# Bidirectional state-space layer with gated convolution branch and output norm

A Trainium2 kernel in Tile, and a series of changes to it. Each change is traced through the code, then its result is given.

The kernel normalises and modulates eight 128-channel tiles of the input, splits them into high and low fp32r parts, and forms each projection from three matmuls per contraction step in `mm3`. While `late.fir` is open, `toeplitz` builds the state-space factors in 16 steps, with `bbar` called on every fourth, and `taps` computes the depthwise convolution. A later block runs the state-space part for 32 pairs of groups, using `tensor_tensor_scan`, and stores its output in `y_d`. The closing loop multiplies 16 row tiles by `w_out`, adds the residual and normalises. Data dependencies and slot releases are tracked automatically, and explicit order edges are added by `dv`, `chain`, `inorder` and `behind`.

## The inputs

The reference program's inputs, by name, type and shape:

~~~text
x: float32 [1, 2048, 1024]
c: float32 [1, 1024]
ctx: float32 [1, 256, 1024]
c_ctx: float32 [1024]
norm_g: float32 [1, 1024]
w_ada: float32 [1, 1024, 3072]
b_ada: float32 [1, 3072]
w_in: float32 [1, 1024, 5120]
conv_dw: float32 [1, 31, 1024]
conv_db: float32 [1, 1024]
conv_ln_g: float32 [1, 1024]
conv_ln_b: float32 [1, 1024]
ssm_a_re: float32 [1, 2, 64, 64]
ssm_a_im: float32 [1, 2, 64, 64]
ssm_log_dt: float32 [1, 2, 64]
ssm_b_re: float32 [1, 2, 64, 64, 16]
ssm_b_im: float32 [1, 2, 64, 64, 16]
ssm_c_re: float32 [1, 2, 64, 16, 64]
ssm_c_im: float32 [1, 2, 64, 16, 64]
ssm_d: float32 [1, 1024]
ssm_glu_w: float32 [1, 1024, 1024]
ssm_glu_b: float32 [1, 1024]
w_out: float32 [1, 2048, 1024]
final_g: float32 [1024]
~~~

## The kernel

This version passes the check below. Parts that the changes do not touch are left out, as marked.

~~~python
import math
from contextlib import ExitStack
import concourse.bass as bass
import concourse.tile as tile
from concourse import mybir
F32 = mybir.dt.float32
F32R = mybir.dt.float32r
I32 = mybir.dt.int32
AF = mybir.ActivationFunctionType
ALU = mybir.AluOpType
MUL, ADD, SUB = ALU.mult, ALU.add, ALU.subtract
P = 128
D = 1024
SEQ = 2048
CTX = 256
T = 8
NC_ = SEQ // T
NX = CTX // T
NCOL = NC_ + NX
KT = D // P
NB = SEQ // 512
GR = 64
GH = 16
TAPS = 31
PAD = TAPS // 2
GRIDW = 64
ROWS = SEQ // GRIDW
EPS = 1e-6
LN_QUARTER = ((), (0, 5, 8, 10), (0, 4, 7, 9), (0, 4, 7, 9))
H_LAST = (0, 2, 1, 3)
EARLY = 5
U_BEHIND = (1, 2, 4, 5, 6)
RATE = 4.8
GATES_AHEAD = 2
X_AT = (0, 3, 7, 9)
SQ_H = (0, 1)
MAGIC = 12582912.0
TWO_PI = 2.0 * math.pi
S_C, S_NG, S_BA, S_DW, S_DB, S_LG, S_LB, S_GB, S_D = 0, 16, 24, 48, 296, 304, 312, 320, 328
S_W = 344
C_ID, C_INV, C_POS, C_MASK, C_HPI, C_32, C_MAG = 0, 128, 256, 544, 560, 561, 562
C_W = 564
def _rsqrt(nc, pool, v, n, tag):
    it = pool.tile([P, n], I32, tag=f"{tag}i", name=f"{tag}i")
    y = pool.tile([P, n], I32, tag=f"{tag}y", name=f"{tag}y")
    p = pool.tile([P, n], F32, tag=f"{tag}p", name=f"{tag}p")
    nc.vector.tensor_scalar(it, v.bitcast(I32), 1, None, op0=ALU.logical_shift_right)
    nc.vector.tensor_scalar(y, it, -1.0, 1597463007.0, op0=MUL, op1=ADD)
    yf = y.bitcast(F32)
    for _ in range(3):
        nc.vector.scalar_tensor_tensor(p, yf, -0.5, yf, op0=MUL, op1=MUL)
        nc.vector.tensor_tensor(p, p, v, op=MUL)
        nc.vector.scalar_tensor_tensor(yf, p, 1.5, yf, op0=ADD, op1=MUL)
    return yf
class K:
    pass
def build(ctx: ExitStack, tc: tile.TileContext, ins: dict, out: bass.AP):
    nc = tc.nc
    DR = bass.MemoryType.DRAM
    PS = bass.MemoryType.PSUM
    const = ctx.enter_context(tc.tile_pool(name="const", bufs=1))
    dram = ctx.enter_context(tc.tile_pool(name="dram", bufs=1, space=DR))
    wp = ctx.enter_context(tc.tile_pool(name="wp", bufs=2))
    stage = ctx.enter_context(tc.tile_pool(name="stage", bufs=3))
    mm = ctx.enter_context(tc.tile_pool(name="mm", bufs=3, space=PS))
    parstack = ExitStack()
    par = parstack.enter_context(tc.tile_pool(name="par", bufs=1))
    tp = parstack.enter_context(tc.tile_pool(name="toe", bufs=1))
    u_d = [dram.tile([P, SEQ], F32, name=f"u_d{i}") for i in range(KT)]
    uc_d = [dram.tile([P, CTX], F32, name=f"uc_d{i}") for i in range(KT)]
    y_d = [dram.tile([P, SEQ], F32, name=f"y_d{i}") for i in range(KT)]
    sg_d = [dram.tile([P, SEQ], F32, name=f"sg_d{i}") for i in range(KT)]
    cg_d = [dram.tile([P, SEQ], F32, name=f"cg_d{i}") for i in range(KT)]
    cv_d = [dram.tile([P, SEQ], F32, name=f"cv_d{i}") for i in range(KT)]
    toe_d = [dram.tile([P, 240], F32, name=f"toe_d{i}") for i in range(GR // 4)]
    f_d = [dram.tile([P, 2, 4, P], F32, name=f"f_d{i}") for i in range(GR // 4)]
    gate_d = dram.tile([2, D], F32, name="gate_d")
    mix_d = [dram.tile([4, P, 16, P], F32, name=f"mix_d{i}") for i in range(NB)]
    cst = const.tile([P, C_W], F32, name="cst")
    nc.sync.dma_start(cst, ins["consts"])
    sml = const.tile([P, S_W], F32, name="sml")
# ... lines 82 to 87 left out
    lre = par.tile([P, GR, T], F32, name="lre")
    lim = par.tile([P, GR, T], F32, name="lim")
    mag8, frq, frh, frl, kbr, kbi = (par.tile([P, GR], F32, name=n)
                                     for n in ("mag8", "frq", "frh", "frl", "kbr", "kbi"))
    ada = const.tile([P, 16, 2], F32, name="ada")
    ga = const.tile([P, KT, 2], F32, name="ga")
# ... lines 94 to 98 left out
    def mm3(ps, wh, wl, rh, rl, first, end, link=False):
        i = nc.tensor.matmul(ps, wh, rh, start=first, stop=False)
        if (first or link) and last[0] is not None:
            tc.add_manual_dep(i.ins, last[0].ins.name, mybir.DependencyInfo(
                mybir.DependencyClass.NoSync, mybir.DependencyReason.DATA), reason="order")
        nc.tensor.matmul(ps, wh, rl, start=False, stop=False)
        last[0] = nc.tensor.matmul(ps, wl, rh, start=False, stop=end)
    hh, xraw = {}, {}
    vstack, tstack, xstack, hstack, pstack = (ExitStack() for _ in range(5))
    vp = vstack.enter_context(tc.tile_pool(name="vp", bufs=2))
    xbp = xstack.enter_context(tc.tile_pool(name="xb", bufs=2))
    hpool = {}
    for nb in (0, 1, 3):
        hpool[nb] = hstack.enter_context(tc.tile_pool(name=f"h{nb}", bufs=1, side="right"))
    tstack2 = ExitStack()
    gpp = tstack2.enter_context(tc.tile_pool(name="gpp", bufs=1, space=PS))
    nps = pstack.enter_context(tc.tile_pool(name="nps", bufs=2, space=PS))
    order = [None]
    def inorder(i):
        if order[0] is not None:
            tc.add_manual_dep(i.ins, order[0].ins.name, mybir.DependencyInfo(
                mybir.DependencyClass.NoSync, mybir.DependencyReason.DATA), reason="order")
        order[0] = i
    def load_x(nb):
        for k in range(KT):
            if nb == 2:
                xt = hpool[3].tile([P, 512], F32, tag=f"s{k}", name="xt")
            elif k < 7:
                xt = hpool[nb].tile([P, 512], F32, tag=f"s{8 + k}", name="xt")
            else:
                xt = xbp.tile([P, 512], F32, tag="x", bufs=6, name="xt")
            inorder(nc.sync.dma_start(xt, ins["x_t"][k * P:(k + 1) * P, nb * 512:(nb + 1) * 512]))
            xraw[k, nb] = xt
    def diag(rs, nt):
        dg = stage.tile([P, nt, P], F32, tag="sa", name="dg")
        st(dg, ident.unsqueeze(1).to_broadcast([P, nt, P]), float(D), rs.unsqueeze(2).to_broadcast([P, nt, P]),
           op0=MUL, op1=MUL)
        return dg
    def squares(xts, n, nb=None):
        if nb not in (2, 3):
            ss = nps.tile([P, n], F32, tag="ss", bufs=1, name="ss")
        for k in range(KT):
            if nb in SQ_H:
                sq = hpool[nb].tile([P, n], F32, tag=f"s{k}", name="sq")
            elif nb is not None and k == 0:
                sq = stage.tile([P, n], F32, tag="sa", name="sqa")
            else:
                sq = xbp.tile([P, n], F32, tag="sq", name="sq")
# ... lines 147 to 155 left out
        if nb not in (2, 3):
            sc, one = stage.tile([P, n], F32, tag="sa", name="ssc"), cst[:, C_32:C_32 + 1]
            act(sc, ss, AF.Copy)
        return sc, one
    def rms(tag, sums, n):
        nt = n // P
        sc, one = sums
        tm = nps.tile([P, nt], F32, tag="misc", bufs=1, name="sst")
        for i in range(nt):
            nc.tensor.matmul(tm[:, i:i + 1], sc[:, i * P:(i + 1) * P], one, start=True, stop=True)
        v = const.tile([P, nt], F32, tag="nv" + tag, name="nv")
        vs(v, tm, EPS, None, op0=ADD)
        rs = _rsqrt(nc, const, v, nt, "nr" + tag)
        rb = nps.tile([P, n], F32, tag="rb", name="rb")
# ... lines 170 to 173 left out
    def modulate(xts, rb, n, which, part_of):
        for k in range(KT):
            hi, lo = part_of(k)
            sh_ = ada[:, k, which:which + 1]
            st(xts[k], xts[k], ga[:, k, which:which + 1], rb, op0=MUL, op1=MUL)
            act(hi, xts[k], AF.Identity, bias=sh_)
            st(lo, xts[k], sh_, hi.bitcast(F32), op0=ADD, op1=SUB)
    def xs_of(nb):
        return [xraw[k, nb] for k in range(KT)]
    def part_of(nb):
        def f(k):
            hh[k, nb] = (hpool[nb].tile([P, 512], F32R, tag=f"s{2 * k}", name="hi"),
                         hpool[nb].tile([P, 512], F32R, tag=f"s{2 * k + 1}", name="lo"))
            return hh[k, nb]
        return f
    def weights(src, pool=wp, tag=""):
        raw = wp.tile([P, KT, P], F32, tag="wraw", bufs=1, name="wraw")
        nc.sync.dma_start(raw, src)
        return split(raw, pool, tag)
    def split(raw, pool=wp, tag=""):
        hi = pool.tile([P, KT, P], F32R, tag=f"whi{tag}", name="whi")
        lo = pool.tile([P, KT, P], F32R, tag=f"wlo{tag}", name="wlo")
        act(hi, raw, AF.Copy)
        pt(lo, raw, hi.bitcast(F32), op=SUB)
        return hi, lo
    def project(w, rhs, nb, ks=range(KT), ps=None):
        if ps is None:
            ps = mm.tile([P, 512], F32, tag="mm", name="ps")
        for k in ks:
            rh, rl = rhs[k, nb]
            mm3(ps, w[0][:, k], w[1][:, k], rh, rl, k == 0, k == KT - 1, k == ks[0])
        return ps
    def chain(m):
        tc.add_manual_dep(m.ins, last[0].ins.name, mybir.DependencyInfo(
            mybir.DependencyClass.NoSync, mybir.DependencyReason.DATA), reason="order")
    def w_in(ct):
        return weights(ins["w_in"][ct])
    late = K()
    def both(first, held, then):
        yield from first
        while held:
            yield glu(*held.pop())
        yield from then
    dlast = [None]
    def dv(i):
        if dlast[0] is not None:
            tc.add_manual_dep(i.ins, dlast[0].ins.name, mybir.DependencyInfo(
                mybir.DependencyClass.NoSync, mybir.DependencyReason.DATA), reason="order")
        dlast[0] = i
    def conv_tile(ct):
        v = vp.tile([P, SEQ], F32, tag="v", name="v")
        if ct < KT // 2:
            vq = v.rearrange("p (e c a) -> p a e c", e=2, a=T // 2)
            half = [v.rearrange("p (e r m) -> p e r m", e=2, m=GRIDW // 2)[:, e] for e in range(2)]
        else:
            vq = v.rearrange("p (c a e) -> p a e c", e=2, a=T // 2)
            half = [v.rearrange("p (m e w) -> p e m w", e=2, w=GRIDW)[:, e] for e in range(2)]
        return v, vq, half
    def glu_gate(vq, ps, nb):
        act(vq[:, nb], ps.rearrange("p (j c) -> p j c", j=2), AF.Sigmoid)
    def glu(vq, ps, nb):
        return vt(vq[:, nb], ps.rearrange("p (j c) -> p j c", j=2), vq[:, nb], op=MUL)
    def taps(ct, v, half):
        row = ct < KT // 2
        kw = sml[:, S_DW + TAPS * ct:S_DW + TAPS * (ct + 1)]
        M = GRIDW // 2 if row else ROWS // 2
        shp = [P, ROWS, M] if row else [P, M, GRIDW]
        q_shp = [P, ROWS, M + 1] if row else [P, M + 1, GRIDW]
        def at(t_, lo, hi):
            return t_[:, :, lo:hi] if row else t_[:, lo:hi, :]
        S_ = late.fir.tile(shp, F32, tag="S", name="fS")
        p_ = late.fps.tile(shp, F32, tag="P", name="fP")
        q_ = late.fir.tile(q_shp, F32, tag="Q", name="fQ")
        r_ = late.fps.tile(shp, F32, tag="R", name="fR")
# ... lines 248 to 267 left out
        if row:
            y = [v.rearrange("p (a e r b) -> p e r b a", a=T // 2, e=2, r=ROWS)[:, e] for e in range(2)]
            tk = [t_.rearrange("p r (b a) -> p r b a", a=T // 2) for t_ in (p_, r_, S_)]
            qk = [q_[:, :, i:i + M].rearrange("p r (b a) -> p r b a", a=T // 2) for i in range(2)]
        else:
            y = [v.rearrange("p (j m e b) -> p e m b j", j=T, m=M, e=2)[:, e] for e in range(2)]
            tk = [t_.rearrange("p m (b j) -> p m b j", j=T) for t_ in (p_, r_, S_)]
            qk = [q_[:, i:i + M, :].rearrange("p m (b j) -> p m b j", j=T) for i in range(2)]
        yield vt(y[0], tk[0], qk[0], op=ADD)
# ... lines 277 to 279 left out
    def b_load(q):
        bq = late.fir.tile([P, 2, 16, GH], F32, tag="bq", name="bq")
        for i, nm in enumerate(("b_re", "b_im")):
            nc.sync.dma_start(bq[:, i], ins[nm][:, 16 * q:16 * q + 16, :])
        return bq
    def bbar(q, bq):
        g_ = slice(16 * q, 16 * q + 16)
        shp = [P, 16, GH]
        bb = late.fir.tile([P, 33, GH], F32, tag="bb", name="bb")
        tb = stage.tile(shp, F32, tag="sa", name="tb")
        bbr, bbn = bb[:, 0:16], bb[:, 16:32]
        nc.gpsimd.memset(bb[:, 32], 0.0)
        a, b = (t_[:, g_].unsqueeze(2).to_broadcast(shp) for t_ in (br, bi))
        dv(vt(bbr, bq[:, 0], a, op=MUL))
        dv(vt(tb, bq[:, 1], b, op=MUL))
        dv(vt(bbr, bbr, tb, op=SUB))
        dv(vt(bbn, bq[:, 0], b, op=MUL))
        dv(vt(tb, bq[:, 1], a, op=MUL))
        dv(st(bbn, bbn, -1.0, tb, op0=MUL, op1=SUB))
        return bb
    def toeplitz():
        for b4 in range(GR // 4):
            g0 = 4 * b4
            cc = late.fir.tile([P, 2, 4, GH], F32, tag="cc", bufs=2, name="cc")
# ... lines 304 to 308 left out
            for h in range(2):
                ff = tp.tile([P, 2, 2, T, GH], F32, tag="ff", bufs=2, name="ff")
                shp = [P, 2, T, GH]
                g_ = slice(g0 + 2 * h, g0 + 2 * h + 2)
                cr, ci = (cc[:, i, 2 * h:2 * h + 2].unsqueeze(2).to_broadcast(shp) for i in range(2))
                lr_, li_ = (l[:, g_].unsqueeze(3).to_broadcast(shp) for l in (lre, lim))
                for i, (p, q, op) in enumerate(((lr_, li_, SUB), (li_, lr_, ADD))):
                    pp = late.fir.tile(shp, F32, tag="pp", bufs=4, name="pp")
                    pt(ff[:, i], cr, p, op=MUL)
                    pt(pp, ci, q, op=MUL)
                    sums.append((ff[:, i], pp, op))
                fs.append(ff)
            yield
            if b4 % 4 == 0:
                bb = bbar(b4 // 4, bq)
            yield
            for f_, pp, op in sums:
                dv(vt(f_, f_, pp, op=op))
            for h in range(2):
                nc.sync.dma_start(f_d[b4][:, :, 2 * h:2 * h + 2], fs[h].rearrange("p i g j h -> p i g (j h)"))
            yield
            tz = gpp.tile([P, 512], F32, tag="g", name="tz")[:, 0:2 * P].rearrange("p (d q) -> p d q", d=2)
            first = True
            for d in range(2):
                for i in range(2):
                    for pr, par in ((0, 0), (0, 1), (1, 0), (1, 1)):
                        sl = slice(64 * par, 64 * par + 64)
                        q4, n = 2 * pr + par, 16 * i + 4 * (b4 % 4) + 2 * pr + d
                        m = nc.tensor.matmul(tz[32 * q4:32 * q4 + 32, d],
                                             bb[sl, n:n + 2, :].rearrange("p g h -> p (g h)"),
                                             fs[pr][sl, i, d].rearrange("p j h -> p (j h)"),
                                             start=(i == 0), stop=(i == 1), skip_group_check=True)
                        if first:
                            chain(m)
                        first = False
            last[0] = m
            yield
            tzs = late.fir.tile([P, 240], F32, tag="tzs", name="tzs")
# ... lines 347 to 351 left out
    def scan_in(ct, w, nbs):
        for nb in nbs:
            ps = project(w, hh, nb)
            us = stage.tile([P, 512], F32, tag="sa", name="us")
            act(us.rearrange("p (j c) -> p j c", j=2)[:, ::-1], ps.rearrange("p (j c) -> p j c", j=2), AF.Copy)
            nc.sync.dma_start(u_d[ct][:, (NB - 1 - nb) * 512:(NB - nb) * 512], us)
    def scan_in_ctx(ct, w):
        ps = mm.tile([P, CTX], F32, tag="mm", name="psc")
        for k in range(KT):
            mm3(ps, w[0][:, k], w[1][:, k], late.hch[:, k], late.hcl[:, k], k == 0, k == KT - 1)
        us = late.sp.tile([P, CTX], F32, tag="usc", bufs=4, name="usc")
        act(us.rearrange("p (j c) -> p j c", j=T)[:, ::-1], ps.rearrange("p (j c) -> p j c", j=T), AF.Copy)
        nc.sync.dma_start(uc_d[ct], us)
    gates = [(16 + ct, cg_d[ct]) for ct in range(KT)] + [(32 + ct, sg_d[ct]) for ct in range(KT)]
    def gate_tile(w, dst, nbs):
        for nb in nbs:
            ps = project(w, hh, nb)
            gs = stage.tile([P, 512], F32, tag="sa", name="gs")
            act(gs, ps, AF.Silu)
            nc.sync.dma_start(dst[:, nb * 512:(nb + 1) * 512], gs)
    def gate_tiles():
        for ct, dst in gates[:-2]:
            w = w_in(ct)
            for nb in range(NB):
                yield gate_tile(w, dst, (nb,))
        ws = [w_in(ct) for ct, _ in gates[-2:]]
        for nb in H_LAST:
            for w, (_, dst) in zip(ws, gates[-2:]):
                yield gate_tile(w, dst, (nb,))
    with tc.tile_pool(name="wa", bufs=4, side="right") as wap, \
            tc.tile_pool(name="st", bufs=1, side="right") as sp:
        are = sp.tile([P, GR], F32, name="are")
        aim = sp.tile([P, GR], F32, name="aim")
        ldt = sp.tile([P, GR], F32, name="ldt")
# ... lines 386 to 390 left out
        for i in range(4):
            cr = xbp.tile([P, 2, CTX], F32, tag="x", bufs=6, name="cr")
# ... lines 393 to 395 left out
        for h in (1, 0):
            for k in range(KT):
                for c in range(2):
                    wa = hpool[3 if h else 1].tile([P, 512], F32, tag=f"s{2 * k + c}", name="wa")
# ... lines 400 to 403 left out
        for i, ct in enumerate([*range(24, 32), 8, 0, 24]):
            wa = wap.tile([P, KT, P], F32, tag="wa", name="wuc")
# ... lines 406 to 411 left out
        sil = sp.tile([P, KT, 32], F32, name="sil")
# ... lines 413 to 415 left out
        def sm(dt=F32, tag=None):
            cnt[0] += 1
            return sp.tile([P, GR], dt, tag=tag or f"sm{cnt[0]}", name=f"sm{cnt[0]}")
# ... lines 419 to 477 left out
        IH = 1.2734375
        IL = T / TWO_PI - IH
# ... lines 480 to 498 left out
        br = tp.tile([P, GR], F32, name="br")
        bi = tp.tile([P, GR], F32, name="bi")
# ... lines 501 to 503 left out
        nc.vector.reciprocal(den, den)
        vt(br, lr1, are, op=MUL)
        vt(t0, li, aim, op=MUL)
        vt(br, br, t0, op=ADD)
        vt(br, br, den, op=MUL)
        vt(bi, li, are, op=MUL)
        vt(t0, lr1, aim, op=MUL)
        vt(bi, bi, t0, op=SUB)
        vt(bi, bi, den, op=MUL)
        kr, ki = sm(), sm()
        vt(kr, lr, c8, op=MUL)
# ... lines 515 to 518 left out
        vt(ki, ki, t0, op=SUB)
        vt(kbr, kr, br, op=MUL)
        vt(t0, ki, bi, op=MUL)
        vt(kbr, kbr, t0, op=SUB)
        vt(kbi, kr, bi, op=MUL)
        vt(t0, ki, br, op=MUL)
        vt(kbi, kbi, t0, op=ADD)
        rbc = rms("c", squares(cxs, CTX), CTX)
        ba = sml[:, S_BA:S_BA + 16].rearrange("p (i c) -> p i c", c=4)
        for h in (1, 0):
            adps = (nps if h else mm).tile([P, 512], F32, tag="misc" if h else "mm", bufs=1 if h else 3, name="adps")
            for k in range(KT):
                for c in range(2):
                    nc.tensor.matmul(adps[32 * c:32 * c + 32], sil[:, k], was[h, k, c],
                                     start=(k == 0), stop=(k == KT - 1), skip_group_check=True)
            adc = stage.tile([64, 512], F32, tag="sa", name="adc")
            act(adc, adps[0:64], AF.Copy)
            adt = nps.tile([P, 4, 64], F32, tag="misc", bufs=1, name="adt")
# ... lines 537 to 546 left out
        late.hch = vp.tile([P, KT, CTX], F32R, tag="v", name="hch")
        late.hcl = vp.tile([P, KT, CTX], F32R, tag="v", name="hcl")
        modulate(cxs, rbc, CTX, 1, lambda k: (late.hch[:, k], late.hcl[:, k]))
        rbs = {0: rms("x", sums, 512)}
        def ctx_in(cts):
            for ct in cts:
                scan_in_ctx(ct, w0 if ct == 0 else split(uws[ct]))
        def modulated(nb):
            modulate(xs_of(nb), rbs[nb], 512, 0, part_of(nb))
            if nb + 1 < NB:
                rbs[nb + 1] = rms("x", squares(xs_of(nb + 1), 512, nb + 1), 512)
# ... lines 558 to 560 left out
        pw = [tp.tile([P, GR, T], F32, tag="ff", bufs=2, name="pw") for i in range(2)]
        tw = sp.tile([P, GR, 4], F32, name="tw")
# ... lines 563 to 566 left out
        for w in (2, 4):
# ... lines 568 to 572 left out
            st(l2i, xr_, 2.0, xi_, op0=MUL, op1=MUL)
            a = l2r.unsqueeze(2).to_broadcast([P, GR, w])
            b = l2i.unsqueeze(2).to_broadcast([P, GR, w])
            vt(pw[0][:, :, w:2 * w], pw[0][:, :, 0:w], a, op=MUL)
            vt(tw[:, :, 0:w], pw[1][:, :, 0:w], b, op=MUL)
# ... lines 578 to 584 left out
        db = vp.tile([P, 2, KT], F32, tag="db", bufs=1, name="db")
        comb = vp.tile([P, KT, 16], F32, tag="comb", bufs=1, name="comb")
# ... lines 587 to 594 left out
        wu = vp.tile([P, 2, KT, P], F32R, tag="v", name="wu")
        act(wu[:, 0], uws[10], AF.Copy)
        pt(wu[:, 1], uws[10], wu[:, 0].bitcast(F32), op=SUB)
    hpool[2] = hstack.enter_context(tc.tile_pool(name="h2", bufs=1, side="right", reuse_waits="tile"))
    silg = const.tile([P, KT], F32, name="silg")
    act(silg, sml[:, S_C:S_C + 16:2], AF.Silu)
    def gate_rows(k):
        for c in range(2):
            r = 64 * (k % 2) + 32 * c
            wg = stage.tile([P, 512], F32, tag="sa", name="wag")
            nc.sync.dma_start(wg, ins["w_ada"][k * P:(k + 1) * P, 2048 + c * 512:2560 + c * 512])
            nc.tensor.matmul(gps[r:r + 1], silg[:, k:k + 1], wg, start=(k < 2), stop=(k >= KT - 2),
                             skip_group_check=True)
    modulated(2)
    modulated(3)
    gps = gpp.tile([P, 512], F32, tag="g", name="gps")
# ... lines 611 to 617 left out
    def gate_out():
        for i in range(2):
            for c in range(2):
                gr = stage.tile([1, 512], F32, tag="sa", name="gr")
                g_ = act(gr, gps[64 * i + 32 * c:64 * i + 32 * c + 1], AF.Copy)
                tc.add_manual_dep(g_.ins, late.fr.ins.name, mybir.DependencyInfo(
                    mybir.DependencyClass.NoSync, mybir.DependencyReason.DATA), reason="order")
                nc.sync.dma_start(gate_d[i:i + 1, c * 512:(c + 1) * 512], gr)
    xstack.close()
    pstack.close()
    with tstack, tc.tile_pool(name="fir", bufs=1, reuse_waits="tile") as late.fir, \
            tc.tile_pool(name="firps", bufs=1, space=PS, reuse_waits="tile") as late.fps:
# ... lines 630 to 632 left out
        def drain():
            for i in fir[0]:
                dv(i)
# ... lines 636 to 689 left out
    with tc.tile_pool(name="st0", bufs=1, reuse_waits="tile") as s0p, \
            tc.tile_pool(name="ss", bufs=2, reuse_waits="tile") as s2p, tc.tile_pool(name="ss1", bufs=1, reuse_waits="tile") as s1p, \
            tc.tile_pool(name="ssps", bufs=1, space=PS, reuse_waits="tile") as sps:
        G = 2
        NBL = GR // G
        shp = [P, G, T, GH]
        KBs, blk = {}, {}
        def load(b):
            k = blk[b] = K()
            k.U = s2p.tile([P, G, NX + NC_ + NX], F32, tag="U", bufs=3, name="U")
# ... lines 700 to 706 left out
            if b % 2 == 0:
                B_ = [par.tile([P, 4, GH], F32, tag=f"B{i}", name=f"B{i}") for i in range(2)]
# ... lines 709 to 711 left out
        def load_out(b):
            k = blk[b]
            h2 = slice((b % 2) * G, (b % 2) * G + G)
            k.F = s2p.tile([P, 2, G, P], F32, tag="F", name="F")
            nc.sync.dma_start(k.F, f_d[b // 2][:, :, h2])
            k.M = s2p.tile([P, G, P], F32, tag="M", name="M")
            for g in range(G):
                gg = G * b + g
                tv = toe_d[gg // 4][32 * (gg % 4):32 * (gg % 4) + GH]
                nc.sync.dma_start(k.M[:, g], bass.AP(tv.tensor, tv.offset, [[GH, T], [240, GH], [1, P]]))
        def inputs(b):
# ... lines 723 to 725 left out
            if b % 2 == 0:
                B_ = KBs[b // 2]
                KB = KBs[b // 2] = [par.tile([P, 4, GH], F32, tag=f"KB{i}", bufs=2, name=f"KB{i}") for i in range(2)]
                kt = par.tile([P, 4, GH], F32, tag="kt", name="kt")
# ... lines 730 to 737 left out
            KB = KBs[b // 2]
            l = [t_[:, gs_].unsqueeze(3).to_broadcast(shp) for t_ in (lre, lim)]
            a = [t_[:, h2].unsqueeze(2).to_broadcast(shp) for t_ in KB]
            X = tp.tile([P, 2, G, T, GH], F32, tag="ff", bufs=2, name="X")
            X = [X[:, i] for i in range(2)]
            xp = par.tile(shp, F32, tag="xp", name="xp")
# ... lines 744 to 749 left out
            et = mm.tile([P, G, 2, P], F32, tag="mm", name="et")
            for g in range(G):
                for i in range(2):
                    m = nc.tensor.transpose(et[:, g, i], X[i][:, g].rearrange("p j h -> p (j h)"), ident)
                    if g == 0 and i == 0:
                        chain(m)
            last[0] = m
            k = blk[b]
            k.E = tp.tile([P, G, 2, P], F32, tag="ff", bufs=2, name="E")
            late.e = act(k.E, et, AF.Copy)
        def frame(b):
            g0, k = G * b, blk[b]
            sn = k.sn = s2p.tile([P, G, NCOL], F32, tag="sn", name="sn")
            cs = k.cs = s2p.tile([P, G, NCOL], F32, tag="cs", name="cs")
# ... lines 764 to 772 left out
        def chunk_states(b):
            k = blk[b]
            S = sps.tile([P, 3, 512], F32, tag="S", name="S")
# ... lines 776 to 778 left out
            for d in range(2):
                for i in range(2):
                    o = (2 * d + i) * NCOL
                    c0 = 0
                    while c0 < NCOL:
                        c1 = min(NCOL, (o + c0) // 512 * 512 + 512 - o)
                        for g in range(G):
                            h_ = slice(64 * g, 64 * g + 64)
                            first = m is None
                            m = nc.tensor.matmul(Sf[h_, o + c0:o + c1], k.E[:, d, i, h_], seq[g][d][:, c0:c1],
                                                 start=True, stop=True, skip_group_check=True)
                            if first:
                                chain(m)
# ... lines 792 to 795 left out
        def turn_in(b):
            k = blk[b]
            tt = k.tt = [s0p.tile([P, G, NCOL], F32, tag=f"t{i}", name=f"t{i}") for i in range(4)]
            vt(tt[0], k.Sr, k.cs, op=MUL)
            vt(tt[1], k.Si, k.sn, op=MUL)
            vt(tt[2], k.Sr, k.sn, op=MUL)
            vt(tt[3], k.Si, k.cs, op=MUL)
            vt(tt[0], tt[0], tt[1], op=ADD)
            vt(tt[2], tt[2], tt[3], op=SUB)
        def recur(b):
            g0, k, tt = G * b, blk[b], blk[b].tt
            L = NCOL - 1
            for src, dst in ((tt[0], tt[1]), (tt[2], tt[3])):
                for d in range(2):
                    nc.vector.tensor_tensor_scan(dst[:, d, 0:L], mag8[:, g0 + d:g0 + d + 1].to_broadcast([P, L]),
                                                 src[:, d, 0:L], 0.0, op0=MUL, op1=ADD)
            Or, Oi = (tt[i][:, :, NX - 1:NX - 1 + NC_] for i in (1, 3))
            c_, s_ = k.cs[:, :, NX:NCOL], k.sn[:, :, NX:NCOL]
            q0, q1 = tt[0][:, :, 0:NC_], tt[2][:, :, 0:NC_]
            H = k.H = [s1p.tile([P, G, NC_], F32, tag=f"H{i}", name=f"H{i}") for i in range(2)]
            vt(q0, Or, c_, op=MUL)
# ... lines 817 to 821 left out
        def readout(b):
            k = blk.pop(b)
            Y = sps.tile([P, G, 512], F32, tag="Y", name="Y")[:, :, 0:NC_]
            for g in range(G):
                m = nc.tensor.matmul(Y[:, g], k.M[:, g], k.U[:, g, NX:NCOL], start=True, stop=False,
                                     skip_group_check=True)
                if g == 0:
                    chain(m)
            for i in range(2):
                for d in range(2):
                    for g in range(G):
                        h_ = slice(64 * g, 64 * g + 64)
                        hs = k.H[i][h_, d, ::-1] if d else k.H[i][h_, d]
                        m = nc.tensor.matmul(Y[:, g], k.F[h_, i, d], hs, start=False, stop=(i == 1 and d == 1),
                                             skip_group_check=True)
            last[0] = m
            ys = stage.tile([P, G, NC_], F32, tag="sa", name="ys")
            late.ys[b] = act(ys, Y, AF.Copy)
            for g in range(G):
                gg = G * b + g
                r0 = (gg % 8) * GH
                nc.sync.dma_start(y_d[gg // 8][r0:r0 + GH].rearrange("h (j c) -> j h c", j=T), ys[:, g])
        late.ys = {}
        load(0)
        load_out(0)
# ... lines 847 to 872 left out
    rpool = [ystack.enter_context(tc.tile_pool(name=n, bufs=1, side="right", reuse_waits="tile"))
             for n in ("y0", "gw0", "gw1", "y1")]
    mrp = ctx.enter_context(tc.tile_pool(name="mr", bufs=2, reuse_waits="tile"))
    lp = ctx.enter_context(tc.tile_pool(name="lx", bufs=1, reuse_waits="tile"))
    lps = ctx.enter_context(tc.tile_pool(name="lnps", bufs=1, space=PS, reuse_waits="tile"))
    ops = ctx.enter_context(tc.tile_pool(name="ops", bufs=3, space=PS, reuse_waits="tile"))
    gp = ystack.enter_context(tc.tile_pool(name="gl", bufs=2, reuse_waits="tile"))
    yy = {}
    def slot(i, shape, name):
        return [rpool[i // 4].tile(shape, F32R, tag=f"{n}{i}", name=name + n) for n in ("h", "l")]
    def mixed(nb, k):
        return mix_d[nb].rearrange("t p k q -> p t k q")[:, :, k, :]
    def part(hi, lo, raw, src, eng=vt):
        nc.sync.dma_start(raw, src)
        act(hi, raw, AF.Copy)
        eng(lo, raw, hi.bitcast(F32), op=SUB)
    fixed, tail = [False], {}
    def seq(e, i):
        if fixed[0]:
            if e in tail:
                behind(i, tail[e])
            tail[e] = i
        return i
    def behind(i, j):
        tc.add_manual_dep(i.ins, j.ins.name, mybir.DependencyInfo(
            mybir.DependencyClass.NoSync, mybir.DependencyReason.DATA), reason="order")
    def ld(dst, src_):
        return seq("SP", nc.sync.dma_start(dst, src_))
    def ac(*a_, **k_):
        return seq("ACT", act(*a_, **k_))
    def ve(*a_, **k_):
        return seq("DVE", vt(*a_, **k_))
    y2s = {}
    def y_load(nb, p):
        y2 = y2s[nb, p] = mrp.tile([P, 2, 512], F32, tag="mr", name="y2")
        for i in range(2):
            ld(y2[:, i], y_d[2 * p + i][:, nb * 512:(nb + 1) * 512])
    def places(nb, p):
        hi2, lo2 = slot((12 if nb % 2 else 0) + p, [P, 2, 512], "y")
        for i in range(2):
            yy[2 * p + i, nb] = (hi2[:, i], lo2[:, i])
        return hi2, lo2
    def gelu(y_, hi, lo):
        g_ = ac(y_, y_, AF.Gelu_apprx_tanh)
        ac(hi, y_, AF.Copy)
        ve(lo, y_, hi.bitcast(F32), op=SUB)
        return g_
    def activated(nb, p):
        gelu(y2s.pop((nb, p)), *places(nb, p))
    def layer_norm(nb):
        sl = slice(nb * 512, nb * 512 + 512)
        xs = []
        for ct in range(KT):
            if ct % 2 == 0:
                x2 = wp.tile([P, 2, 512], F32, tag="whi" if ct < 4 else "wlo", name="lx")
            ld(x2[:, ct % 2], cv_d[ct][:, sl])
            xs.append(x2[:, ct % 2])
        sm_ = lp.tile([P, 512], F32, tag="ls", name="lsum")
# ... lines 931 to 934 left out
        mu = lps.tile([P, 512], F32, tag="mu", name="mu")
        m = last[0] = chained(nc.tensor.matmul(mu, inv, sm_, start=True, stop=True))
        sq_ = lp.tile([P, 512], F32, tag="ls", name="lsq")
        for ct in range(KT):
# ... lines 939 to 941 left out
            else:
                s_ = stage.tile([P, 512], F32, tag="sa", name="ls")
# ... lines 944 to 946 left out
        va = lps.tile([P, 4], F32, tag="va", name="va")
# ... lines 948 to 952 left out
        vv = const.tile([P, 4], F32, tag="nvx", name="vv")
# ... lines 954 to 956 left out
        def gate(p):
            gt = wp.tile([P, 2, 512], F32, tag="wraw", bufs=1, name="lg")
            for i in range(2):
                ld(gt[:, i], cg_d[2 * p + i][:, sl])
            return gt
        gt = gate(0)
        yield
        rb = lps.tile([P, 512], F32, tag="mu", name="rb")
# ... lines 965 to 984 left out
    def chained(m):
        chain(m)
        return m
    wo, wr = {}, {}
    def w_load(i):
        k = (i + 8) % 16
        wr[i] = wp.tile([P, 1024], F32, tag="whi" if i // 2 % 2 else "wlo", name="wor")
        ld(wr[i], ins["w_out"][k * P:(k + 1) * P, :])
    def w_split(i):
        raw = wr.pop(i)
        hi, lo = wo[(i + 8) % 16] = slot(i, [P, 1024], "wo")
        ac(hi, raw, AF.Copy)
        ve(lo, raw, hi.bitcast(F32), op=SUB)
    def mix_in(t_, hf):
        mr = mrp.tile([P, 8, P], F32, tag="mr", name="mr")
        ld(mr, mix_d[t_ // 4][t_ % 4][:, 8 * hf:8 * hf + 8])
        return mr
    def split_mix(mr, hf):
        mh = lp.tile([P, 8, P], F32R, tag=f"lx{2 * hf + 1}", name="mh")
        ml = lp.tile([P, 8, P], F32R, tag=f"lx{2 * hf}", name="ml")
        ac(mh, mr, AF.Copy)
        ve(ml, mr, mh.bitcast(F32), op=SUB)
        return mh, ml
    gw, lns = [], [layer_norm(nb) for nb in range(NB)]
    gts, yfs = {}, {}
    def gate_in(n):
        gts[n] = gp.tile([P, 512], F32, tag="gg", bufs=3, name="gg")
        ld(gts[n], sg_d[n % KT][:, n // KT * 512:(n // KT + 1) * 512])
    def gate_y(n):
        yf = yfs[n] = gp.tile([P, 512], F32, tag="yf", bufs=3, name="yf")
        hi, lo = yy[n % KT, n // KT]
        ve(yf, hi.bitcast(F32), lo.bitcast(F32), op=ADD)
        ve(yf, yf, gts.pop(n), op=MUL)
    def gated(n, ps):
        nb, ct = n // KT, n % KT
        sg = gp.tile([P, 512], F32, tag="gsg", name="gsg")
        ac(sg, ps, AF.Sigmoid, bias=sml[:, S_GB + ct:S_GB + ct + 1])
        yf = yfs.pop(n)
        ve(yf, yf, sg, op=MUL)
        ld(mixed(nb, KT + ct), yf.rearrange("p (t q) -> p t q", q=P))
    gbc = lp.tile([P, 1024], F32, name="gbc")
    mrs, ms = [None, None], {}
    def bias_in(src_):
        late.row = wp.tile([P, 1024], F32, tag="wraw", bufs=1, name="grow")
        ld(late.row, src_.broadcast_to([P, 1024]))
    def bias_add():
        ve(gbc, gbc, late.row, op=ADD)
    def ln():
        next(lns[0])
# ... lines 1034 to 1058 left out
    raws = [rpool[0].tile([P, 2, 512], F32, tag=f"l{p + 1}", name="yr") for p in range(3)]
    raws.append(wp.tile([P, 2, 512], F32, tag="wraw", bufs=1, name="yr"))
    for k in range(KT - 1):
        nc.sync.dma_start(raws[k // 2][:, k % 2], y_d[k][:, 0:512])
    for p in range(3):
        behind(gelu(raws[p], *places(0, p)), late.ys[NBL - 3] if p else late.e)
    hi2, lo2 = places(0, 3)
    behind(gelu(raws[3][:, 0], hi2[:, 0], lo2[:, 0]), late.ys[NBL - 3])
    for ct in range(KT):
        hi, lo = slot(4 + ct, [P, KT, P], "gw")
        raw = rpool[3].tile([P, KT, P], F32, tag=f"{'hl'[ct % 2]}{12 + ct // 2}", name="gwr")
        part(hi, lo, raw, ins["glu_w"][ct])
        gw.append((hi, lo))
    pss = [(mm if ct < 3 else ops).tile([P, 512], F32, tag="mm", name="ps") for ct in range(EARLY)]
    for ct in range(EARLY):
        project(gw[ct], yy, 0, range(KT - 1), pss[ct])
    nc.sync.dma_start(raws[3][:, 1], y_d[KT - 1][:, 0:512])
    fixed[0] = True
    for n in range(3):
        gate_in(n)
# ... lines 1079 to 1087 left out
    for n in range(NB * KT):
        ct, nb = n % KT, n // KT
        if n < EARLY:
            ps = project(gw[ct], yy, nb, [KT - 1], pss[ct])
        else:
            ps = project(gw[ct], yy, nb, ps=(mm if n % 2 else ops).tile([P, 512], F32, tag="mm", name="ps"))
# ... lines 1094 to 1098 left out
        for f in aside[n]:
            f()
    fixed[0] = False
    ystack.close()
    with tc.tile_pool(name="op", bufs=2, reuse_waits="tile") as op:
        ov = out.rearrange("(c j) d -> j c d", j=T)
        xv = ins["x"].rearrange("(c j) d -> j c d", j=T)
        def row(t_):
            return t_ // 2, slice((t_ % 2) * P, (t_ % 2 + 1) * P)
        def evacuate(i, cs_, ps, xt, sq):
            n = cs_.stop - cs_.start
            tm = stage.tile([P, 512], F32, tag="sa", name="tm")[:, 0:n]
            vt(tm, ps, gbc[:, cs_], op=MUL)
            vt(xt[:, cs_], tm, xt[:, cs_], op=ADD)
            act(tm, xt[:, cs_], AF.Square, accum_out=sq[:, i:i + 1])
        def finish(t_, cols, xt, sq):
            for i in range(2, len(cols)):
                vt(sq[:, 0:1], sq[:, 0:1], sq[:, i - 1:i], op=ADD)
            vt(sq[:, 0:1], sq[:, 0:1], sq[:, len(cols) - 1:len(cols)], op=ADD)
            vs(sq[:, 0:1], sq[:, 0:1], 1.0 / D, EPS, op0=MUL, op1=ADD)
            rs = _rsqrt(nc, op, sq[:, 0:1], 1, "ors")
            if t_ < 15:
                st(xt, xt, rs, fg, op0=MUL, op1=MUL)
                nc.sync.dma_start(ov[row(t_)[0], row(t_)[1], :], xt)
                return
            act(xt[:, 0:512], late.gx[:, 0:512], AF.Identity, scale=rs)
            vs(xt[:, 512:1024], late.gx[:, 512:1024], rs, None, op0=MUL)
            nc.scalar.dma_start(ov[row(t_)[0], row(t_)[1], 0:512], xt[:, 0:512])
            nc.sync.dma_start(ov[row(t_)[0], row(t_)[1], 512:1024], xt[:, 512:1024])
        fg = op.tile([P, 1024], F32, bufs=1, name="fg")
        nc.sync.dma_start(fg, ins["final_g"].broadcast_to([P, 1024]))
        for t_ in range(16):
            pool = mm if t_ % 2 == 0 else ops
            cols = [slice(0, 512), slice(512, 1024)] if t_ < 15 else [slice(0, 512), slice(512, 768), slice(768, 1024)]
            pss = [pool.tile([P, 512], F32, tag="mm", name="pso")[:, 0:c.stop - c.start] for c in cols]
            xt = op.tile([P, 1024], F32, tag="ox", name="ox")
            nc.sync.dma_start(xt, xv[row(t_)[0], row(t_)[1], :])
            sq = op.tile([P, 3], F32, tag="osq", name="osq")
            parts = {}
            def product(k8, i):
                mh, ml = parts[k8]
                for k in range(8):
                    w = wo[8 * k8 + k]
                    mm3(pss[i], mh[:, k], ml[:, k], w[0][:, cols[i]], w[1][:, cols[i]],
                        k8 == 1 and k == 0, k8 == 0 and k == 7, k == 0)
            for k8 in (1, 0):
                if t_ == 0:
                    parts[k8] = ms[k8]
                else:
                    parts[k8] = split_mix(mrs[1 - k8], k8)
                if 0 < t_ < 15:
                    mrs[1 - k8] = mix_in(t_ + 1, k8)
                if t_ < 15:
                    for i in range(2):
                        product(k8, i)
                        if k8 == 0:
                            evacuate(i, cols[i], pss[i], xt, sq)
                        if t_ < 12 and 4 * (t_ % 4) + 2 * (1 - k8) + i in LN_QUARTER[t_ // 4 + 1]:
                            next(lns[t_ // 4 + 1])
            if t_ == 15:
                for i in range(3):
                    product(1, i)
                    product(0, i)
                    evacuate(i, cols[i], pss[i], xt, sq)
                    if i == 0:
                        late.gx = wp.tile([P, 1024], F32, tag="wraw", bufs=1, name="gx")
                    vt(late.gx[:, cols[i]], xt[:, cols[i]], fg[:, cols[i]], op=MUL)
            finish(t_, cols, xt, sq)
_INS = ['x', 'x_t', 'ctx_t', 'w_ada', 'w_in', 'glu_w', 'w_out', 'final_g', 'b_gate', 'a_re', 'a_im', 'log_dt',
        'b_re', 'b_im', 'c_re', 'c_im', 'smalls', 'consts']
def _layout(i):
    import numpy as np
    def chan(v, n):
        return np.asarray(v).reshape(n, P).T
    a = {}
    a['x'] = np.asarray(i['x'])[0]
    a['x_t'] = np.asarray(i['x'])[0].reshape(NC_, T, D).transpose(2, 1, 0).reshape(D, SEQ)
    a['ctx_t'] = np.asarray(i['ctx'])[0].reshape(NX, T, D).transpose(2, 1, 0).reshape(D, CTX)
    a['w_ada'] = np.asarray(i['w_ada'])[0]
# ... lines 1178 to 1182 left out
    for n in ('re', 'im'):
        a['a_' + n] = np.asarray(i['ssm_a_' + n])[0].reshape(2, GR // 2, 2, 64).transpose(2, 3, 1, 0).reshape(P, GR)
        a['b_' + n] = (np.asarray(i['ssm_b_' + n])[0].reshape(2, GR // 2, 2, 64, GH).transpose(2, 3, 1, 0, 4)
                       .reshape(P, GR, GH))
        a['c_' + n] = (np.asarray(i['ssm_c_' + n])[0].reshape(2, GR // 2, 2, GH, 64).transpose(2, 4, 1, 0, 3)
                       .reshape(P, GR, GH))
    a['log_dt'] = np.asarray(i['ssm_log_dt'])[0].reshape(2, GR // 2, 2).transpose(2, 1, 0).reshape(2, GR)
    sml = np.zeros((P, S_W), np.float32)
    sml[:, S_C:S_C + 16:2] = chan(i['c'], 8)
# ... lines 1192 to 1214 left out
def kernel(**inputs):
    import numpy as np
    import concourse.bacc as bacc
    from concourse.bass_utils import run_bass_kernel_spmd
    nc = bacc.Bacc("TRN2", target_bir_lowering=False, num_devices=1)
    lay = _layout(inputs)
    arrays, ins = {}, {}
    for name in _INS:
        arr = lay[name]
        arrays[f"in_{name}"] = arr
        ins[name] = nc.dram_tensor(f"in_{name}", arr.shape, mybir.dt.from_np(arr.dtype), kind="ExternalInput").ap()
    out = nc.dram_tensor("out_0", (SEQ, D), F32, kind="ExternalOutput").ap()
    with tile.TileContext(nc, schedule_with_timeline_sim=True) as tc, ExitStack() as ctx:
        build(ctx, tc, ins, out)
    r = run_bass_kernel_spmd(nc, [arrays], core_ids=[0])
    return r.results[0]["out_0"].reshape(1, SEQ, D)
~~~

## The check

Each version is built for the chip and then run in the instruction-level simulator with its race detector on. The run must end, and the outputs must be finite and agree with the reference within bounds. A version can fail by a data race (a PSUM bank conflict among them), a semaphore race, a deadlock, NaN or inf, wrong values, a read of memory that it has not written, or a refusal by the build. The simulator fills memory that was never written with NaN and refuses most reads of bytes that still belong to an earlier tile. Tile gives a tile its slot at its first write; tiles of one tag take their slots in the order in which the code first writes them, while other ready work may be reordered; a deadlock over slots is found when the kernel is built.

## Change 1, to the kernel above

~~~diff
--- before.py
+++ after.py
@@ -286,7 +286,7 @@
         g_ = slice(16 * q, 16 * q + 16)
         shp = [P, 16, GH]
         bb = late.fir.tile([P, 33, GH], F32, tag="bb", name="bb")
-        tb = stage.tile(shp, F32, tag="sa", name="tb")
+        tb = late.fir.tile(shp, F32, tag="tb", name="tb")
         bbr, bbn = bb[:, 0:16], bb[:, 16:32]
         nc.gpsimd.memset(bb[:, 32], 0.0)
         a, b = (t_[:, g_].unsqueeze(2).to_broadcast(shp) for t_ in (br, bi))
~~~

The change moves `bbar`'s scratch tile `tb` from the shared `sa` tag of `stage` to a tag of its own in `late.fir`, where it has one slot. Two things are to be checked: whether `late.fir` with the added `tb` slot fits in SBUF beside the pools open with it, and whether each later `bbar` call's first write of `tb` comes after the previous call's last read.

In `late.fir` one `tb` slot holds 16 × 16 fp32 values, 1 KiB per partition. The printed tiles of that pool are `S` 4 KiB, `Q` 4.25, `bq` 2, `bb` 2.06, two `cc` 1, four `pp` 4 and `tzs` 0.94, so with `tb` it takes 19.25 KiB. Counted beside it are four `hpool` pools of 16 tags at 2 KiB, 128 KiB together, then `wp` 20, `vp` 16.6, `par` 8.25, `stage` 6, `tp` 4.5 and the printed `const` tiles 3.9. These sum to about 206.4 KiB, under the 208 KiB that the Trainium skill's SBUF page gives as usable.

`bbar` runs where `b4 % 4 == 0`, four times in 16 steps. Of its six `dv` instructions the second writes `tb` first, and the sixth, `dv(st(bbn, bbn, -1.0, tb, op0=MUL, op1=SUB))`, reads it last. `dv` sets each instruction after its first behind `dlast[0]`, so the next call's write stands behind that read. The slot's release needs nothing later in the chain, so no circle forms.

Verdict: it passes the check.

Result: the version passed the check.

## Change 2, to the kernel above

~~~diff
--- before.py
+++ after.py
@@ -496,8 +496,8 @@
         act(c8, f8, AF.Abs)
         act(c8, c8, AF.Sin, scale=-6.283185, bias=hpi)
         den = sm()
-        br = tp.tile([P, GR], F32, name="br")
-        bi = tp.tile([P, GR], F32, name="bi")
+        br = vp.tile([P, GR], F32, bufs=1, name="br")
+        bi = vp.tile([P, GR], F32, bufs=1, name="bi")
         vt(den, are, are, op=MUL)
         vt(t0, aim, aim, op=MUL)
         vt(den, den, t0, op=ADD)
~~~

The change allocates `br` and `bi` from `vp`, with one slot each, instead of from `tp`. Two things are to be checked: whether the bytes of `br` and `bi` in `vp` stay theirs until the last `bbar` call has read them, and whether `vp`, enlarged by the two tiles, fits in SBUF beside every pool that is open with it.

`br` and `bi` are `[P, GR]` fp32, 256 bytes each per partition. In `vp` each takes a tag of its own name with `bufs=1`, while the other printed tiles of `vp` use `v`, `db` and `comb`. The rotating `v` slots, rewritten by `wu` and the convolution tiles, are therefore other bytes. The `vt` steps that end in `vt(bi, bi, den, op=MUL)` write the pair. The `kbr` and `kbi` products read them, and so do four `dv` instructions in each of the four `bbar` calls, through `a` and `b`. A tile's release depends on all its accessors, so the bytes stay theirs until the fourth call has read them.

`tp` loses 512 bytes and keeps two `ff` slots of 2 KiB; `vp` grows from 16 KiB plus 576 bytes to 16 KiB plus 1088. `tp` is entered before `vp`, and `inputs` still takes `X` and `k.E` from it after `late.fir` has closed. While both pools are open, as they are under `late.fir`, the two changes cancel and the space left for other pools is the same. The enlarged `vp` fits.

Verdict: it passes the check.

Result: the version passed the check.

## Change 3, on top of change 2

This one passes the check and is taken as given; later changes start from it.

~~~diff
--- before.py
+++ after.py
@@ -835,7 +835,7 @@
                         m = nc.tensor.matmul(Y[:, g], k.F[h_, i, d], hs, start=False, stop=(i == 1 and d == 1),
                                              skip_group_check=True)
             last[0] = m
-            ys = stage.tile([P, G, NC_], F32, tag="sa", name="ys")
+            ys = s1p.tile([P, G, NC_], F32, tag="ys", name="ys")
             late.ys[b] = act(ys, Y, AF.Copy)
             for g in range(G):
                 gg = G * b + g
@@ -1148,9 +1148,16 @@
                     parts[k8] = split_mix(mrs[1 - k8], k8)
                 if 0 < t_ < 15:
                     mrs[1 - k8] = mix_in(t_ + 1, k8)
+                if t_ == 0 and k8 == 0:
+                    for k in range(8):
+                        for i in range(2):
+                            w = wo[k]
+                            mm3(pss[i], ms[0][0][:, k], ms[0][1][:, k], w[0][:, cols[i]], w[1][:, cols[i]],
+                                False, k == 7, True)
                 if t_ < 15:
                     for i in range(2):
-                        product(k8, i)
+                        if t_ > 0 or k8 == 1:
+                            product(k8, i)
                         if k8 == 0:
                             evacuate(i, cols[i], pss[i], xt, sq)
                         if t_ < 12 and 4 * (t_ % 4) + 2 * (1 - k8) + i in LN_QUARTER[t_ // 4 + 1]:
~~~

## Change 4, on top of change 3

~~~diff
--- before.py
+++ after.py
@@ -286,7 +286,7 @@
         g_ = slice(16 * q, 16 * q + 16)
         shp = [P, 16, GH]
         bb = late.fir.tile([P, 33, GH], F32, tag="bb", name="bb")
-        tb = stage.tile(shp, F32, tag="sa", name="tb")
+        tb = late.fir.tile(shp, F32, tag="pp", bufs=4, name="tb")
         bbr, bbn = bb[:, 0:16], bb[:, 16:32]
         nc.gpsimd.memset(bb[:, 32], 0.0)
         a, b = (t_[:, g_].unsqueeze(2).to_broadcast(shp) for t_ in (br, bi))
~~~

The change allocates `bbar`'s `tb` from the four-slot `pp` tag of `late.fir` instead of from `sa` in `stage`. Two things are to be checked: whether the `pp` slot of `tb` matches its shape and is rewritten only after `bbar`'s last read, and whether a `pp` slot can be released before `tb`'s first write under the order that `dv` imposes.

`tb` is `[P, 16, GH]`, 256 fp32 values or 1 KiB per partition, and a `pp` tile is `[P, 2, T, GH]`, also 256 values. Either shape fills a slot of the tag exactly. A slot is handed on only after every accessor of its tile, so `tb` could not be overwritten before the sixth `dv` instruction of `bbar` reads it. That place holds.

At `b4` 0 the loops over `h` and `i` run 2 × 2 times, and each pass writes one `pp` tile with `pt(pp, ci, q, op=MUL)`. All four slots are then held. Their readers are the four `dv(vt(f_, f_, pp, op=op))`, which the code reaches only after `bbar`. Inside `bbar`, `dv(vt(tb, bq[:, 1], b, op=MUL))` is the first write of a fifth tile of the tag, with no slot free.

`dv` sets each instruction behind the one before it, so all four of these readers stand behind the write of `tb`. That write waits for a `pp` slot, the slot waits for one of the readers, and the reader waits for that write. The circle closes in the first `bbar` call, and the build deadlocks.

Verdict: it deadlocks.

Result: the version deadlocked.

~~~text
DeadlockException: Deadlock detected!
Tile xp_5483 (needed by I-5485, InstTensorTensor from kernel.py::745) is waiting for a slot of tag 'xp' (without tag= or offset=, a tile's tag is its name) of pool 'par' (bufs=1); all of that tag's slots are held by xp_5435.
Tile B0_6182 (needed by I-6184, InstDMACopy from kernel.py::710) is waiting for a slot of tag 'B0' (without tag= or offset=, a tile's tag is its name) of pool 'par' (bufs=1); all of that tag's slots are held by B0_5871.
Tile B1_6183 (needed by I-6185, InstDMACopy from kernel.py::710) is waiting for a slot of tag 'B1' (without tag= or offset=, a tile's tag is its name) of pool 'par' (bufs=1); all of that tag's slots are held by B1_5872.
[cut]
~~~
